# A change to a kernel

A Trainium2 kernel in Tile. Each change is traced through the code before it is run; then its result is given, and at the end why.

## The inputs

From the reference program:

~~~python
D_MODEL = 1024
BATCH = 1
SEQ = 256
DEPTH = 2
HEAD_DIM = 64
NSA_Q_HEADS = 6
NSA_KV_HEADS = 2
NSA_HPG = NSA_Q_HEADS // NSA_KV_HEADS
NSA_WIDTH = NSA_Q_HEADS * HEAD_DIM
N_BRANCH = 3
NSA_KV_COLS = N_BRANCH * 2 * NSA_KV_HEADS * HEAD_DIM
CMP_BLOCK = 32
CMP_STRIDE = 16
CMP_HIDDEN = 64
SEL_BLOCK = 64
SEL_TOP_N = 16
WINDOW = 512
FORCE_SCORE = 1.0e4
GLA_HEADS = 6
GLA_DK = 32
GLA_DV = 64
GLA_WIDTH = GLA_HEADS * GLA_DV
GLA_GATE_RANK = 16
GLA_GATE_NORM = 16.0
GLA_CHUNK = 64
POOL_WINDOWS = (2, 4, 8, 16)
POOL_GROUPS = 4
POOL_GROUP = 64
POOL_WIDTH = POOL_GROUPS * POOL_GROUP
MIX_WIDTH = NSA_WIDTH + GLA_WIDTH + POOL_WIDTH
SPLIT_SIZES = (NSA_WIDTH, NSA_KV_COLS, NSA_Q_HEADS * N_BRANCH,
               GLA_HEADS * GLA_DK, GLA_HEADS * GLA_DK, GLA_WIDTH, GLA_GATE_RANK, GLA_WIDTH,
               POOL_WIDTH)
P_IN = sum(SPLIT_SIZES)
D_FF = 4 * D_MODEL
ROPE_THETA = 500000.0
ROPE_DIM = HEAD_DIM // 4
Q_BLOCK = 128
SEL_Q_BLOCK = 32
LN_EPS = 1e-5
CONV_A = 4
def setup_inputs(seed=0):
    out = dict(first_inputs(seed))
    for name, value in second_inputs(seed + 1).items():
        if name != "x":
            out[name + "_2"] = value
    return out
def setup_inputs(seed=0):
    import zlib
    import numpy as np
    out = dict(_drawn_inputs(seed))
    spreads = {}
    factors = {'gla_b_gate': 8.0,
     'gla_norm_g': 8.0,
     'pool_scale': 8.0,
     'l0_lru_b_a_2': 39.829,
     'l0_lru_b_x_2': 8.0,
     'l0_ffn_conv_b_2': 5.399,
     'l1_ssm_conv_b_2': 7.753,
     'l1_ffn_conv_b_2': 8.0,
     'cmp_pos': 4.088}
    for name, (base, spread) in spreads.items():
        noise = np.random.default_rng([zlib.crc32(name.encode()), seed]).standard_normal(out[name].shape)
        drawn = base * np.exp(spread * noise) if base else spread * noise
        out[name] = __import__('jax').numpy.asarray(drawn.astype(out[name].dtype))
    for name, factor in factors.items():
        out[name] = (out[name] * factor).astype(out[name].dtype)
    return out
~~~

## The kernel

This version passes the check below. Parts that the changes do not touch are left out, as marked.

~~~python
from contextlib import ExitStack
import numpy as np
import concourse.bass as bass
import concourse.tile as tile
from concourse import mybir
F32 = mybir.dt.float32
F32R = mybir.dt.float32r
U32 = mybir.dt.uint32
AF = mybir.ActivationFunctionType
OP = mybir.AluOpType
AX = mybir.AxisListType
PSUM = bass.MemoryType.PSUM
# ... lines 13 to 49 left out
def prep1(i, add, vec):
    x = np.asarray(i["x"])[0]
    add("xT", _row_chunks(x.T, 8)[0])
    for l in range(L):
# ... lines 54 to 86 left out
        for n in ("ln1_g", "ln1_b", "ln2_g", "ln2_b"):
            vec(f"{n}{l}", _cols(np.asarray(i[n])[l]))
def consts1(add):
    add("ident", np.eye(128, dtype=np.float32))
    p = np.arange(128)
    add("ones", np.ones((128, 128), np.float32))
# ... lines 93 to 108 left out
    rst = np.ones((64, 768), np.float32)
# ... lines 110 to 140 left out
            yield from all_("bina", 640)
            for n in ("bin", "bouta", "boutx", "boutb"):
                yield from all_(n)
        yield from all_(f"fupa{l}")
        yield from all_(f"fupb{l}")
        for m in range(8):
            yield f"fdna{l}", m, 1024
            if m % 2 == 0:
                yield f"fdnb{l}", m // 2, 768
class Kern:
    def __init__(self, ctx, tc, a, vecs, nvec):
        self.ctx, self.tc, self.nc, self.a, self.vecs = ctx, tc, tc.nc, a, vecs
        E = ctx.enter_context
        self.const = E(tc.tile_pool(name="const", bufs=1))
        self.wraw = E(tc.tile_pool(name="wraw", bufs=3))
        self.whl = E(tc.tile_pool(name="whl", bufs=6))
        self.pp = E(tc.tile_pool(name="pp", bufs=1, space=PSUM))
        self.gi = 0
        self.nvec = nvec
        self.epst = {}
        self.order, self.raws = weights(a), []
    def tables(self, name, behind=None):
        with self.tc.issue_after(behind.ins) if behind else ExitStack():
            self.nc.scalar.preload_act_table_set(name)
    def eps(self, v):
        if v not in self.epst:
            t = self.const.tile([128, 1], F32, name=f"c{len(self.epst)}")
            self.nc.vector.memset(t, v)
            self.epst[v] = t
        return self.epst[v]
    def cload(self, name, pool=None, eng=None):
        ap = self.a[name]
        t = (pool or self.const).tile(list(ap.shape), F32, name=name)
        (eng or self.nc.sync).dma_start(t, ap)
        return t
    def v(self, name, k=0, p=128):
        o = self.vecs[name] + k
        return self.vec[0:p, o:o + 1]
    BANKS = {"mm": 2, "a": 2, "b": 1, "c": 1, "d": 2}
    GEMM = ("mm", "mm", "a", "a", "b", "c")
    def bank(self, tag="d"):
        return self.pp.tile([128, 512], F32, tag=tag, bufs=self.BANKS[tag], name=tag)
    def mbank(self):
        return self.bank("mm")
    def gbank(self):
        self.gi += 1
        return self.bank(self.GEMM[self.gi % len(self.GEMM)])
    def wchunk(self, ap, piece=1024):
        key, out = self.ready
        assert key == (ap.tensor.name, ap.offset, piece), (key, ap.tensor.name, ap.offset, piece)
        self.advance()
        return out
    def fetch(self):
        nxt = next(self.order, None)
        if nxt:
            name, i, piece = nxt
            ap = self.a[name][i]
            n = ap.shape[-1]
            raw = self.wraw.tile([128, 2048], F32, tag="raw", name="raw")
            self.dma = self.nc.sync.dma_start(raw[:, :n], ap)
            self.raws.append(((ap.tensor.name, ap.offset, piece), raw, n, piece))
    def advance(self):
        nc = self.nc
        if not self.raws:
            return
        key, raw, n, piece = self.raws.pop(0)
        out = []
        for s in range(0, n, piece):
            h = self.whl.tile([128, 1024], F32R, tag="wh", name="wh")[:, :piece]
            l = self.whl.tile([128, 1024], F32R, tag="wl", name="wl")[:, :piece]
            nc.scalar.activation(h, raw[:, s:s + piece], AF.Copy)
            nc.vector.tensor_tensor(l, raw[:, s:s + piece], h, op=OP.subtract)
            out.append((h, l))
        self.ready = key, out
        self.fetch()
    def warm(self, n, x, behind=None):
        with self.tc.issue_after(behind.ins) if behind else ExitStack():
            d = self.bank()
            for _ in range(n):
                self.nc.tensor.matmul(d[:, 0:128], lhsT=x, rhs=x, start=True, stop=True)
    def mm3(self, out, lh, ll, rh, rl, first, last, **kw):
        mm = self.nc.tensor.matmul
        mm(out, lhsT=lh, rhs=rh, start=first, stop=False, **kw)
        mm(out, lhsT=lh, rhs=rl, start=False, stop=False, **kw)
        self.pe = mm(out, lhsT=ll, rhs=rh, start=False, stop=last, **kw)
    def pair(self, f):
        with self.tc.issue_after(f(1).ins):
            f(0)
    def split(self, xh, xl, x):
        self.nc.scalar.activation(xh, x, AF.Copy)
        self.nc.vector.tensor_tensor(xl, x, xh, op=OP.subtract)
    def layernorm(self, pool, h, g, b, xh, xl, after=None, nd=7):
        nc = self.nc
        V, A = nc.vector, nc.scalar
        nt = lambda name: pool.tile([128, 272], F32, name=name, tag=name, bufs=1)[:, :256]
        z0 = nt("z0")
        csb = pool.tile([128, 272], F32R, name="c", tag="u", bufs=2)[:, :256]
        acc = pool.tile([128, 512], F32, name="acc2", tag="acc2", bufs=1)
        state = {}
        if xh is not None:
            gb = view(self.vec, self.vecs[g], [[1, 8], [8, 2]])
            assert self.vecs[b] == self.vecs[g] + 8
            self.split(*(x[:, :, 256:258] for x in self.X), gb)
        def first(k, y):
            if k == 0:
                V.scalar_tensor_tensor(z0, h[:, 0], ALPHA, y, op0=OP.mult, op1=OP.add)
                cp = self.bank()
                nc.tensor.matmul(cp[:, :256], lhsT=self.ones, rhs=z0, start=True, stop=True)
                A.activation(csb, cp[:, :256], AF.Copy, scale=1.0 / 128)
                V.tensor_tensor(h[:, 0], z0, csb, op=OP.subtract)
            else:
                V.scalar_tensor_tensor(h[:, k], h[:, k], ALPHA, y, op0=OP.mult, op1=OP.add)
        def shift(o):
            nc.tensor.matmul(o, lhsT=self.minus, rhs=csb, start=False, stop=True)
        def add(k, y):
            V.tensor_tensor(h[:, k], y, h[:, k], op=OP.add)
        def head():
            st = state["st"]
            m, m2, rs = nt("m"), nt("z0"), nt("rs")
            self.mrs = m, rs
            A.activation(m2, st[:, 0:256], AF.Square, scale=1.0 / D)
            V.scalar_tensor_tensor(m2, st[:, 256:512], 1.0 / D, m2, op0=OP.mult, op1=OP.subtract)
            A.activation(m, st[:, 0:256], AF.Copy, scale=1.0 / D)
            A.activation(m2, m2, AF.Ln, bias=self.eps(LN_EPS))
            A.activation(rs, m2, AF.Exp, scale=-0.5)
            for k in range(3):
                V.tensor_tensor(h[:, k], h[:, k], m, op=OP.subtract)
        def stats(k):
            if xh is not None:
                A.activation(xh[:, k], h[:, k], AF.Copy, scale=self.v(g, k))
                V.scalar_tensor_tensor(xl[:, k], h[:, k], self.v(g, k), xh[:, k], op0=OP.mult, op1=OP.subtract)
            sq = pool.tile([128, 272], F32, name="sq", tag="sq", bufs=3)[:, :256]
            A.activation(sq, h[:, k], AF.Square)
            if k == 0:
                state["sq"] = sq
            elif k == 1:
                V.tensor_tensor(acc[:, 0:256], h[:, 0], h[:, 1], op=OP.add)
                V.tensor_tensor(acc[:, 256:512], state["sq"], sq, op=OP.add)
            elif k < nd:
                V.tensor_tensor(acc[:, 0:256], acc[:, 0:256], h[:, k], op=OP.add)
                V.tensor_tensor(acc[:, 256:512], acc[:, 256:512], sq, op=OP.add)
            else:
                mm = nc.tensor.matmul
                if k == nd:
                    state["st"] = self.bank()
                    mm(state["st"], lhsT=self.ones, rhs=acc, start=True, stop=False, skip_group_check=True)
                st = state["st"]
                mm(st[:, 0:256], lhsT=self.ones, rhs=h[:, k], start=False, stop=k == 7, skip_group_check=True)
                last = mm(st[:, 256:512], lhsT=self.ones, rhs=sq, start=False, stop=k == 7, skip_group_check=True)
                if k == 7:
                    if xh is None:
                        self.warm(WARM, self.ones, last)
                    head()
        def finish():
            m, rs = self.mrs
            for k in range(8):
                V.scalar_tensor_tensor(h[:, k], h[:, k], self.v(g, k), rs, op0=OP.mult, op1=OP.mult)
                if xh is not None:
                    A.activation(xh[:, k], h[:, k], AF.Identity, bias=self.v(b, k))
                    V.scalar_tensor_tensor(xl[:, k], h[:, k], self.v(b, k), xh[:, k], op0=OP.add, op1=OP.subtract)
                else:
                    A.activation(h[:, k], h[:, k], AF.Identity, bias=self.v(b, k))
                    after(k)
                if k + 3 < 8:
                    V.tensor_tensor(h[:, k + 3], h[:, k + 3], m, op=OP.subtract)
            if xh is not None:
                for k in range(8):
                    A.activation(h[:, k], h[:, k], AF.Identity, bias=self.v(b, k))
        return first, shift, add, stats, finish
    def gemm_x(self, chunks, normal=False):
        n = 256 if normal else 258
        ps = [self.gbank()[:, :n] for _ in range(4)]
        k = 0
        for c in range(chunks.shape[0]):
            for wh, wl in self.wchunk(chunks[c]):
                for j in range(2):
                    for m in range(4):
                        s = slice(j * 512 + m * 128, j * 512 + m * 128 + 128)
                        self.mm3(ps[m], wh[:, s], wl[:, s], self.X[0][:, k, :n], self.X[1][:, k, :n], k == 0, k == 7)
                    k += 1
        return ps
    def normed(self, ps):
        V, A = self.nc.vector, self.nc.scalar
        m, rs = self.mrs
        w = self.w1.tile([128, 2], F32, name="xw", tag="m2", bufs=4)
        t = self.nrm.tile([128, 272], F32, name="xt", tag="u", bufs=2)[:, :256]
        A.activation(w, ps[:, 256:258], AF.Copy)
        V.scalar_tensor_tensor(t, m, w[:, 0:1], ps[:, 0:256], op0=OP.mult, op1=OP.subtract)
        V.tensor_tensor(t, t, rs, op=OP.mult)
        return t, w[:, 1:2]
    def first_block(self, h, after, late):
        with ExitStack() as c:
            E, tc = c.enter_context, self.tc
            self.c1 = E(tc.tile_pool(name="c1", bufs=1))
            xh, xl = (x[:, :, 0:256] for x in self.X)
            nc = self.nc
            z = self.c1.tile([128, 6, 128], F32, name="azero")
            nc.gpsimd.memset(z, 0.0)
            self.asb = z
            self.warm(10, z[:, 0])
            self.split(xh[:, 0:2], xl[:, 0:2], h[:, 0:2])
            self.advance()
            for k in range(2, 8, 2):
                self.split(xh[:, k:k + 2], xl[:, k:k + 2], h[:, k:k + 2])
            k = {}
            self.vec = self.c1.tile([128, self.nvec[0]], F32, name="vec1")
            nc.sync.dma_start(self.vec, self.a["vec1"])
            self.k1 = k
            def consts(*names):
                for n in names:
                    k[n] = self.cload(n, self.c1)
            self.minus = self.c1.tile([128, 128], F32R, name="minus")
            nc.scalar.activation(self.minus, self.ident, AF.Copy, scale=-1.0)
            self.consts = [lambda: consts("rope"), lambda: consts("ones64", "nmask", "gmask"), late]
            self.S = self.c1.tile([64, 3, 3, 128], F32, name="S")
            nc.gpsimd.memset(self.S, 0.0)
            self.kcb = self.c1.tile([128, 32], F32, name="kcb")
            nc.gpsimd.memset(self.kcb, 0.0)
            self.hxz = self.c1.tile([128, 2, 96], F32, name="hxz")
            nc.gpsimd.memset(self.hxz, 0.0)
            self.cTb = self.c1.tile([96, 3, 128], F32, name="cTb")
            nc.gpsimd.memset(self.cTb, 0.0)
            self.upad = self.c1.tile([128, 2, 272], F32, name="upad")
            nc.gpsimd.memset(self.upad, 0.0)
            finish = None
            for l in range(L):
                with ExitStack() as c2:
                    self.p1 = c2.enter_context(tc.tile_pool(name="p1", bufs=1))
                    self.w1 = c2.enter_context(tc.tile_pool(name="w1", bufs=2))
                    finish = self.mix1(l, h, xh, xl, finish)
                with ExitStack() as c2:
                    self.p1 = c2.enter_context(tc.tile_pool(name="p1f", bufs=1))
                    self.w1 = c2.enter_context(tc.tile_pool(name="w1f", bufs=2))
                    finish = self.ffn1(l, h, xh, xl, after, finish)
            finish()
    def mix1(self, l, h, xh, xl, finish):
        nc, a, p1, w1, k1 = self.nc, self.a, self.p1, self.w1, self.k1
        mm = nc.tensor.matmul
# ... lines 379 to 381 left out
        if l:
            finish()
# ... lines 384 to 403 left out
        def tok(n, evac, hooks={}):
# ... lines 405 to 408 left out
            for i in range(ap.shape[0]):
                pcs = self.wchunk(ap[i], 2 * C)
                for j in range(nk):
# ... lines 412 to 414 left out
                    rh, rl = wh[:, c], wl[:, c]
                    for t in range(2):
                        s = slice(t * 128, t * 128 + 128)
                        mm(ps[t][:, :C], lhsT=xh[:, k, s], rhs=rh, start=k == 0, stop=False)
                        mm(ps[t][:, :C], lhsT=xh[:, k, s], rhs=rl, start=False, stop=False)
                        self.pe = mm(ps[t][:, :C], lhsT=xl[:, k, s], rhs=rh, start=False, stop=k == 7)
# ... lines 421 to 427 left out
        def fm(n, evac, hooks={}):
            (wh, wl), = self.wchunk(a[f"winf{l}"][n])
            ps = self.mbank()[:, :256]
            for k in range(8):
                s = slice(k * 128, k * 128 + 128)
                self.mm3(ps, wh[:, s], wl[:, s], xh[:, k], xl[:, k], k == 0, k == 7)
# ... lines 434 to 513 left out
            for p in range(2):
                b = self.bank()[:, :256]
                mm(b, lhsT=pw[:, p * 128:p * 128 + 128], rhs=pl[:, p], start=True, stop=True)
                t = w1.tile([128, 256], F32, name="pm", tag="og")
                A.activation(t, b, AF.Identity, scale=self.v(f"psc{l}", p))
                self.split(mh[:, p], ml[:, p], t)
        G = []
        def front():
            G.extend(self.gla_front(l, gq, gk, glT, wg2, rst))
            for p in range(2):
                pool(p)
        kT = p1.tile([128, 3, 256], F32, name="kT", tag="kT")
        vcT = p1.tile([128, 256], F32, name="vcT", tag="vcT")
        ksb = p1.tile([128, 2, 6, 64], F32, name="ksb", tag="gos")
        tb = [p1.tile([128, 512], F32, name=f"tb{j}", tag=f"tb{j}")[:, 0:480].rearrange("p (i g n) -> p i g n", g=2, n=15)
              for j in range(2)]
        hx = w1.tile([128, 30], F32, name="hx", tag="hx")
        vc = p1.tile([96, 128], F32, name="vc", tag="vc")
        def blocks():
            to_T(kT, ksb)
            for j, src in enumerate((kT[:, 0], vcT)):
                for par in range(2):
                    for g in range(2):
                        s = slice(g * 64, g * 64 + 64)
                        V.tensor_tensor(tb[j][par * 64:par * 64 + 64, :, g, :],
                                        view(src[s], par, [[2, 16], [16, 15]]),
                                        view(pos[s], j * 32 + par, [[2, 16], [0, 15]]), op=OP.add)
        def hidden():
            hp = self.bank()
            for i in range(16):
                for j in range(2):
                    mm(hp[j * 64:j * 64 + 64, 0:30], lhsT=cw1[:, j, i], rhs=tb[j][:, i].rearrange("p a b -> p (a b)"),
                       start=i == 0, stop=i == 15)
            hu = w1.tile([128, 30], F32, name="hu", tag="hu")
            A.activation(hx, hp[:, 0:30], AF.Copy)
            V.tensor_tensor(hu, hx, hx, op=OP.mult)
            V.tensor_scalar(hu, hu, -2.0 * 0.7978845608028654 * 0.044715, -2.0 * 0.7978845608028654, op0=OP.mult, op1=OP.add)
            V.tensor_tensor(hu, hu, hx, op=OP.mult)
            V.tensor_scalar(hu, hu, 80.0, None, op0=OP.min)
            self.sigm_from_neg(hu, hu)
            V.tensor_tensor(hx[0:64], hx[0:64], hu[0:64], op=OP.mult)
            for g in range(2):
                b = lambda x: view(x[64:128], g * 15, [[0, 3], [1, 15]])
                V.tensor_tensor(view(self.hxz[64:128], g * 96 + g * 16, [[32, 3], [1, 15]]), b(hx), b(hu), op=OP.mult)
        def compressed():
            cb = self.bank()
            for g in range(2):
                mm(cb[g * 64:g * 64 + 64, 0:15], lhsT=w2[0:64], rhs=hx[0:64, g * 15:g * 15 + 15], start=True, stop=True)
            vb = self.bank()
            for g in range(2):
                mm(vb[0:96, g * 64:g * 64 + 64], lhsT=self.hxz[64:128, g], rhs=w2[64:128], start=True, stop=True)
                A.activation(self.kcb[g * 64:g * 64 + 64, g * 16:g * 16 + 15], cb[g * 64:g * 64 + 64, 0:15], AF.Copy)
            A.activation(vc, vb[0:96, 0:128], AF.Copy)
        vsb = p1.tile([128, 2, 256], F32, name="vsb", tag="vsb")
        gv = p1.tile([128, 2, 384], F32, name="gv", tag="tb")
        gos = p1.tile([128, 3, 256], F32, name="gos", tag="gos")
        tok(3, lambda t, ps: A.activation(gv[:, t], ps[:, :384], AF.Copy), {0: front, 5: lambda: to_T(qT, qsb)})
        tok(0, lambda t, ps: A.activation(ksb[:, t].rearrange("p a b -> p (a b)"), ps[:, :384], AF.Copy),
            {2: pooled, 6: lambda: self.gla_ends(gq, G)})
        rope(ksb)
        gla = self.gla_back(l, G, gv, gos)
        run = lambda *n: lambda: [gla[i]() for i in n]
        fm(0, lambda ps: A.activation(vcT, ps, AF.Copy), {4: run(0)})
        gs = p1.tile([128, 3, 256], F32, name="gs", tag="gy")
        def gate(p, ps):
            og = w1.tile([128, 256], F32, name="og", tag="og")
            A.activation(og, ps, AF.Copy)
            V.tensor_scalar(gs[:, p], og, -1.0, 80.0, op0=OP.mult, op1=OP.min)
            self.sigm_from_neg(gs[:, p], gs[:, p])
            V.scalar_tensor_tensor(gs[:, p], og, self.v(f"ng{l}", p), gs[:, p], op0=OP.mult, op1=OP.mult)
        def gated():
            for p in range(3):
                V.tensor_tensor(gs[:, p], gs[:, p], gos[:, p], op=OP.mult)
                self.split(mh[:, 2 + p], ml[:, 2 + p], gs[:, p])
        fm(4, lambda ps: gate(0, ps), {0: run(1), 4: blocks})
        fm(5, lambda ps: gate(1, ps), {0: run(2), 3: hidden, 6: run(4)})
        fm(6, lambda ps: gate(2, ps), {0: run(3), 2: run(5), 5: compressed})
        nsa = self.nsa(l, qT, kT, vsb, vc, sg, mh, ml)
        step = lambda: next(nsa, None)
        def last_gla():
            gla[6]()
            gated()
        tok(2, lambda t, ps: A.activation(vsb[:, t], ps[:, :256], AF.Copy), {0: last_gla, 2: step, 4: step, 6: step})
        first, shift, add, stats, finish = self.layernorm(self.nrm, h, f"ln1_g{l}", f"ln1_b{l}", xh, xl, nd=6)
        def last(m, o):
            add(m, o)
            stats(m)
        self.gemm(a[f"wouta{l}"], 5, 2, mh[:, 0:5], ml[:, 0:5], first, shift, between=lambda: behind(step))
        for _ in nsa:
            pass
        self.gemm(a[f"woutb{l}"], 3, 4, mh[:, 5:8], ml[:, 5:8], last, bank=self.gbank)
        return finish
    def gemm(self, chunks, nk, per, xh, xl, sink, shift=None, N=256, bank=None, between=None):
        pp = max(d for d in range(1, per + 1) if per % d == 0 and d * nk <= 8)
        m = 0
        for c in range(chunks.shape[0]):
            for wh, wl in self.wchunk(chunks[c], pp * nk * 128):
                for i in range(pp):
                    o = (bank or self.mbank)()[:, :N]
                    for k in range(nk):
                        s = slice((i * nk + k) * 128, (i * nk + k) * 128 + 128)
                        self.mm3(o, wh[:, s], wl[:, s], xh[:, k], xl[:, k], k == 0, k == nk - 1 and not (m and shift))
                        if between and k in (1, 4):
                            between()
                    if m and shift:
                        shift(o)
                    sink(m, o)
                    m += 1
    def ffn1(self, l, h, xh, xl, after, finish):
        nc, a, p1, w1 = self.nc, self.a, self.p1, self.w1
        V, A = nc.vector, nc.scalar
        hh = p1.tile([128, 32, 256], F32R, name="hh", tag="hh")
        hl = p1.tile([128, 32, 256], F32R, name="hl", tag="hl")
        px = self.gemm_x(a[f"wupa{l}"])
        finish()
        def relu2(m, o, **kw):
            r = w1.tile([128, 256], F32, name="r", tag="r")
            v = w1.tile([128, 256], F32, name="v", tag="v")
            A.activation(r, o, AF.Relu, **kw)
            V.tensor_tensor(v, r, r, op=OP.mult)
            self.split(hh[:, m], hl[:, m], v)
        for m in range(4):
            t, b = self.normed(px[m])
            relu2(m, t, scale=-1.0, bias=b)
        self.gemm(a[f"wupb{l}"], 8, 2, xh, xl, lambda m, o: relu2(4 + m, o), bank=self.gbank)
        nxt = (xh, xl) if l < L - 1 else (None, None, after)
        first, shift, add, stats, finish = self.layernorm(self.nrm, h, f"ln2_g{l}", f"ln2_b{l}", *nxt)
        for m in range(8):
            o = self.gbank()[:, :256]
            for half in range(2):
                pcs = self.wchunk(a[f"wdn{l}"][m * 2 + half])
                for j in range(16):
                    k = half * 16 + j
                    wh, wl = pcs[j // 8]
                    s = slice((j % 8) * 128, (j % 8) * 128 + 128)
                    self.mm3(o, wh[:, s], wl[:, s], hh[:, k], hl[:, k], k == 0, k == 31 and not m)
            if m:
                shift(o)
            first(m, o)
            stats(m)
        return finish
    def sigm_from_neg(self, out, nx):
        A = self.nc.scalar
        A.activation(out, nx, AF.Exp)
        A.activation(out, out, AF.Ln, bias=1.0)
        A.activation(out, out, AF.Exp, scale=-1.0)
    def nsa(self, l, qT, kT, vsb, vc, sg, mh, ml):
        nc, p1, w1 = self.nc, self.p1, self.w1
        mm, V, A = nc.tensor.matmul, nc.vector, nc.scalar
        tr = lambda out, in_: nc.tensor.transpose(out, in_, self.ident)
        nm = self.k1["nmask"]
        gp = [slice(g * 64, g * 64 + 64) for g in range(2)]
        qs = [slice(t * 128, t * 128 + 128) for t in range(2)]
        state, o = {}, {}
        def compressed(t):
            P = w1.tile([128, 6, 16], F32, name="pc", tag="pc")
            sc = self.bank("b")
            for h in range(3):
                mm(sc[:, h * 32:h * 32 + 32], lhsT=qT[:, h, qs[t]], rhs=self.kcb, start=True, stop=True)
            V.scalar_tensor_tensor(P, sc[:, 0:96].rearrange("p (s n) -> p s n", n=16), 0.125,
                                   view(nm, 384 + 16 * t, [[0, 6], [1, 16]]), op0=OP.mult, op1=OP.add)
            m = w1.tile([128, 6], F32, name="cm", tag="cm")
            V.tensor_reduce(m, P, axis=AX.X, op=OP.max)
            V.tensor_scalar(m, m, -1.0e25, None, op0=OP.max)
            V.tensor_tensor(P, P, view(m, 0, [[1, 6], [0, 16]]), op=OP.subtract)
            A.activation(P, P, AF.Exp)
            V.tensor_reduce(m, P, axis=AX.X, op=OP.add)
# ... lines 681 to 684 left out
            state["c", t] = P
        def compressed_T(t):
            ct = self.bank("b")
            tr(ct[0:96, 0:128], state["c", t].rearrange("p s n -> p (s n)"))
# ... lines 689 to 691 left out
        def begin(t):
            o[t] = self.bank("c")
            mm(o[t][:, 0:384], lhsT=vc, rhs=self.cTb.rearrange("p h q -> p (h q)"), start=True, stop=False,
               skip_group_check=True)
        def scores(t, h):
# ... lines 697 to 718 left out
            state[t, h] = P
        def transposes(t, h):
            W, nb = 128 * (t + 1), 2 * (t + 1)
            P, PT = state[t, h], []
# ... lines 723 to 737 left out
            state[t, h] = PT
        def outputs(t, h):
            nb, PT = 2 * (t + 1), state[t, h]
            for j in range(nb):
                b, kb = j // (t + 1), j % (t + 1)
                self.pair(lambda g: mm(o[t][gp[g], h * 128:h * 128 + 128],
                                       lhsT=vsb[:, kb, b * 128 + g * 64:b * 128 + g * 64 + 64],
                                       rhs=PT[g][:, j * 128:j * 128 + 128], start=False, stop=j == nb - 1,
                                       skip_group_check=True))
# ... lines 747 to 772 left out
        mm, V, A = nc.tensor.matmul, nc.vector, nc.scalar
# ... lines 774 to 806 left out
    def gla_back(self, l, G, gv, gos):
        nc, p1, w1, k1 = self.nc, self.p1, self.w1, self.k1
        mm, V, A = nc.tensor.matmul, nc.vector, nc.scalar
# ... lines 810 to 838 left out
        def outputs(t):
            q = slice(t * 128, t * 128 + 128)
            o = self.bank()
            for p in range(3):
                c = slice(p * 128, p * 128 + 128)
                for i in range(2):
                    h = 2 * p + i
                    mm(o[i * 64:i * 64 + 64, c], lhsT=gv[:, t, h * 64:h * 64 + 64], rhs=az[:, h], start=p == 0, stop=False,
                       skip_group_check=True)
            for p in range(3):
                for ch in range(2):
                    n = 2 * t + ch
                    if n:
                        mm(o[:, p * 128 + ch * 64:p * 128 + ch * 64 + 64], lhsT=S[:, n - 1, p], rhs=qd[:, p, n * 64:n * 64 + 64],
                           start=False, stop=ch == 1, skip_group_check=True)
            os_ = gos[:, :, q]
            sq = w1.tile([128, 3, 128], F32, name="gsq", tag="gsq", bufs=1)
            A.activation(os_, o[:, 0:384].rearrange("p (a t) -> p a t", a=3), AF.Copy)
            V.tensor_tensor(sq, os_, os_, op=OP.mult)
            sqs[t] = sq
# ... lines 859 to 929 left out
def consts2(add):
# ... lines 931 to 947 left out
    rs = np.ones((128, T2), np.float32)
    rs[:, [0, 16, 144]] = 0
    add("srst", rs)
class Kern2(Kern):
    def run(self, out):
        nc, a, tc = self.nc, self.a, self.tc
        E = self.ctx.enter_context
        st = E(tc.tile_pool(name="st", bufs=1))
        self.nrm = E(tc.tile_pool(name="nrm", bufs=1))
        h = st.tile([128, 8, T2], F32, name="h")
        self.X = [st.tile([128, 8, T2], F32R, name=n) for n in ("xh", "xl")]
# ... lines 959 to 966 left out
        self.ones = self.cload("ones")
        v2 = st.tile([128, self.nvec[1]], F32, name="vec2")
# ... lines 969 to 972 left out
        after, done = self.prenorm(h, lambda k: v2[:, w + k:w + k + 1], 0)
        self.first_block(x, after, late)
# ... lines 975 to 977 left out
        for l in range(2):
            rs = done()
            lo = 0 if l == 0 else 14
            feed, finish = self.postnorm(h, f"mix_post_norm{l}", lo)
            with ExitStack() as c2:
                self.p1 = c2.enter_context(tc.tile_pool(name=f"mx{l}", bufs=1))
                self.w1 = c2.enter_context(tc.tile_pool(name=f"mw{l}", bufs=2))
                (self.griffin if l == 0 else self.mamba)(h, rs, feed)
            after, done = self.prenorm(h, wv(f"ffn_pre_norm{l}"), lo)
            finish(after)
            rs = done()
            lo2 = 0 if l == 0 else 16
            feed, finish = self.postnorm(h, f"ffn_post_norm{l}", lo2)
            with ExitStack() as c2:
                self.p1 = c2.enter_context(tc.tile_pool(name=f"ff{l}", bufs=1))
                self.w1 = c2.enter_context(tc.tile_pool(name=f"fw{l}", bufs=2))
                self.ffn2(l, h, rs, lo, lo2, feed)
            if l == 0:
                after, done = self.prenorm(h, wv("mix_pre_norm1"), 0)
                finish(after)
            else:
                finish(lambda k: nc.sync.dma_start(out[k], h[:, k, 16:T2]))
    def rms_rstd(self, sqs, n, N, warm=False):
        nc = self.nc
        st = self.bank()[:, :N]
        for i, s in enumerate(sqs):
            last = nc.tensor.matmul(st, lhsT=self.ones, rhs=s, start=i == 0, stop=i == len(sqs) - 1)
        if warm:
            self.warm(WARM, self.ones, last)
        rs = self.nrm.tile([128, T2], F32, name="rs", tag="rs", bufs=1)[:, :N]
        nc.scalar.activation(rs, st, AF.Ln, scale=1.0 / n, bias=self.eps(EPS))
        self.last = nc.scalar.activation(rs, rs, AF.Exp, scale=-0.5)
        return rs
    def sumsq(self, state, k, x, N):
        nc = self.nc
        sq = self.nrm.tile([128, T2], F32, name="sq", tag="sq", bufs=3)[:, :N]
        nc.scalar.activation(sq, x, AF.Square)
        if k == 0:
            state["a"] = sq
        elif k < 7:
            acc = state["a"] if k > 1 else self.nrm.tile([128, T2], F32, name="acc", tag="acc", bufs=1)[:, :N]
            nc.vector.tensor_tensor(acc, state["a"], sq, op=OP.add)
            state["a"] = acc
        else:
            state["s"] = [state["a"], sq]
    def prenorm(self, h, w, lo):
        nc = self.nc
        N = T2 - lo
        state = {}
        def after(k):
# ... lines 1028 to 1030 left out
            self.sumsq(state, k, x, N)
        return after, lambda: self.rms_rstd(state["s"], D, N)
    def normalized(self, h, w, rs, lo, z, ks=range(8)):
        N = T2 - lo
        for k in ks:
            u = self.nrm.tile([128, T2], F32, name="u", tag="u", bufs=2)[:, :N]
            self.nc.vector.scalar_tensor_tensor(u, h[:, k, lo:], self.v(w, k), rs, op0=OP.mult, op1=OP.mult)
            self.split(z[0][:, k, lo:], z[1][:, k, lo:], u)
    def scaled(self, o, rs):
        N = o.shape[-1]
# ... lines 1041 to 1043 left out
    def postnorm(self, h, w, lo):
        nc = self.nc
        N = T2 - lo
        y = self.yn
        state = {}
        def feed(k, ps, first=True, last=True):
            if first:
                if last:
                    self.sumsq(state, k, ps, N)
                nc.scalar.activation(y[:, k, :N], ps, AF.Copy, scale=self.v(w, k) if last else 1.0)
            else:
                state["w"] = True
                nc.vector.tensor_tensor(y[:, k, :N], ps, y[:, k, :N], op=OP.add)
                self.sumsq(state, k, y[:, k, :N], N)
        def finish(after):
            rs = self.rms_rstd(state["s"], D, N, True)
            for k in range(8):
                if "w" in state:
# ... lines 1062 to 1065 left out
                after(k)
        return feed, finish
# ... lines 1068 to 1077 left out
    def ffn2(self, l, h, rs, lo, lo2, feed):
# ... lines 1079 to 1082 left out
        X = [x[:, :, lo:] for x in self.X]
        z = [p1.tile([128, 8, T2], F32R, name=f"fz{i}") for i in range(2)]
        Z = [x[:, :, lo:] for x in z]
        self.tables("gelu_apprx_tanh_and_others", self.last)
# ... lines 1087 to 1101 left out
        def gated(j, og, ou):
            g = conv(og, j)
            u = conv(ou, NF + j)
            self.last = A.activation(g, g, AF.Gelu_apprx_tanh)
# ... lines 1106 to 1111 left out
        NU = 13
        for j in range(2, NF):
            if 5 <= j < 13:
                self.normalized(h, f"ffn_pre_norm{l}", rs, lo, z, (j - 5,))
            xh, xl = X if j < NU else Z
            o = []
            for wh, wl in self.wchunk(a[f"fupb{l}"][j - 2]):
                o.append(self.gbank()[:, :N])
                for k in range(8):
                    s = slice(k * 128, k * 128 + 128)
                    self.mm3(o[-1], wh[:, s], wl[:, s], xh[:, k], xl[:, k], k == 0, k == 7)
# ... lines 1123 to 1125 left out
        self.tables("natural_log_exp_and_others", self.last)
# ... lines 1127 to 1142 left out
    def gemm8(self, chunks, xh, xl, N, sink, bank=None, between=None):
        m = 0
        for c in range(chunks.shape[0]):
            for wh, wl in self.wchunk(chunks[c]):
                o = (bank or self.mbank)()[:, :N]
                for k in range(8):
                    s = slice(k * 128, k * 128 + 128)
                    self.mm3(o, wh[:, s], wl[:, s], xh[:, k], xl[:, k], k == 0, k == 7)
# ... lines 1151 to 1154 left out
    def gemm_2(self, chunks, xh, xl, N, sink, between=None):
        pcs = self.wchunk(chunks[0])
        ps = [self.mbank()[:, :N] for _ in range(2)]
        for k in range(8):
            wh, wl = pcs[k // 4]
            for m in range(2):
                s = slice((k % 4) * 256 + m * 128, (k % 4) * 256 + m * 128 + 128)
                self.mm3(ps[m], wh[:, s], wl[:, s], xh[:, k], xl[:, k], k == 0, k == 7)
# ... lines 1163 to 1171 left out
    def softplus(self, x, tmp):
# ... lines 1173 to 1178 left out
        last = A.activation(ln, w, AF.Ln)
# ... lines 1180 to 1182 left out
        return last
    def griffin(self, h, rs, feed):
        nc, a, p1, w1 = self.nc, self.a, self.p1, self.w1
        V, A, mm = nc.vector, nc.scalar, nc.tensor.matmul
        X = self.X
# ... lines 1188 to 1204 left out
        last = self.softplus(sp, p1.tile([128, 4, 8], F32, name="lst"))
# ... lines 1206 to 1212 left out
        with self.tc.issue_after(self.last.ins), self.tc.issue_after(last.ins):
# ... lines 1214 to 1235 left out
        def ev_x(m, o):
            self.conv4(xc[:, m], self.scaled(o, rs), "l", m)
            self.last = lru_gates(m)
# ... lines 1239 to 1246 left out
        def ev_qkv(m, o):
# ... lines 1248 to 1251 left out
            elif m == 1:
# ... lines 1253 to 1264 left out
        qkv = lambda c, **kw: self.gemm8(a["ain"][6 + c:7 + c], *X, T2, lambda m, o: ev_qkv(2 * c + m, o), **kw)
        with self.tc.issue_after(self.last.ins):
            self.tables("natural_log_exp_and_others")
        for c in range(3):
            qkv(c, bank=self.gbank)
            with self.tc.issue_after(self.last.ins):
# ... lines 1271 to 1292 left out
        def attend(blk, hb, par):
# ... lines 1294 to 1329 left out
            def outputs(i0):
                for i in range(i0, i0 + per):
                    for j in range(nb):
                        self.pair(lambda kv: mm(o[KP[kv], i * 128:i * 128 + 128],
                                                lhsT=vA[:, (1 - j, j)[kv] if blk else 0, KP[kv]],
                                                rhs=view(P, 2 * i0 * W + (((i - i0) * 2 + kv) * nb + j) * 128, [[1, 128]]),
                                                start=False, stop=j == nb - 1, skip_group_check=True))
# ... lines 1337 to 1339 left out
            mm(o, lhsT=vM, rhs=PM, start=True, stop=False, skip_group_check=True)
# ... lines 1341 to 1375 left out
        def step():
            with self.tc.issue_after(self.pe.ins), self.tc.issue_after(self.last.ins):
# ... lines 1378 to 1390 left out
    def mamba(self, h, rs, feed):
        nc, a, p1, w1 = self.nc, self.a, self.p1, self.w1
        V, A, mm, tr = nc.vector, nc.scalar, nc.tensor.matmul, nc.tensor.transpose
        X = self.X
        Z = [p1.tile([128, 8, T2], F32R, name=f"sz{i}") for i in range(2)]
# ... lines 1396 to 1409 left out
        self.last = self.softplus(dt, w1.tile([128, 4, T2], F32, name="sst_", tag="scsb", bufs=1))
# ... lines 1411 to 1430 left out
        last = p1.tile([128, 32, 2], F32, name="slast")
        nc.sync.dma_start(last.rearrange("p a b -> p (a b)"), bass.AP(tensor=lcd.tensor, offset=lcd.offset, ap=[[0, 128], [1, 64]]))
# ... lines 1433 to 1435 left out
        V.tensor_tensor(w0, last[0:16, :, 0], c0[:, 0:32], op=OP.subtract)
        V.tensor_tensor(wc, last[:, :, 1], cT[:, 0, 0:32], op=OP.subtract)
# ... lines 1438 to 1441 left out
        def silu(dst, x):
            with self.tc.issue_after(self.last.ins):
# ... lines 1444 to 1449 left out
        def ends():
            A.activation(w0, w0, AF.Exp)
            A.activation(wc, wc, AF.Exp)
            A.activation(dec, last[:, :, 1], AF.Exp)
            V.tensor_tensor(w0, w0, c0[:, 32:64], op=OP.mult)
            V.tensor_tensor(wc, wc, cT[:, 0, 32:64], op=OP.mult)
        def decays(g):
# ... lines 1457 to 1461 left out
            with self.tc.issue_after(self.last.ins if g == 1 else self.silus[-1].ins):
# ... lines 1463 to 1478 left out
                self.last = A.activation(W0, W0, AF.Exp)
            if g:
                self.tables("silu_and_others", self.last)
            self.decay.append((W, W0, e2))
        NORM = range(4, 12)
        def group(g):
# ... lines 1485 to 1490 left out
            def sink(m, o):
# ... lines 1492 to 1495 left out
                elif m == 1:
                    conv_silu(C, o, 24 + g)
                elif m < 4:
# ... lines 1499 to 1525 left out
        def ssd(g, B, C, x, zz, yb, W, W0, e2):
# ... lines 1527 to 1561 left out
            st = self.bank("c")
            pv = w1.tile([128, 2, 4, 64], F32, name="spv", tag="spv", bufs=1)
            mm(st[:, 0:256], lhsT=bt[0:16, 0:128], rhs=xw0.rearrange("p h d -> p (h d)"), start=True, stop=True)
            mm(st[:, 256:512], lhsT=bt[:, 128:256], rhs=xw.rearrange("p h d -> p (h d)"), start=True, stop=True)
            s4 = st.rearrange("p (c h d) -> p c h d", c=2, h=4)
# ... lines 1567 to 1595 left out
            sq = [self.nrm.tile([128, T2], F32, name="sq", tag="sq", bufs=3) for _ in range(2)]
            for j in range(2):
                A.activation(sq[j][:, lo:], yb[:, j, lo:], AF.Square)
            yield
            ss = self.bank("b")[:, lo:T2]
            for j in range(2):
                mm(ss, lhsT=self.ones, rhs=sq[j][:, lo:], start=j == 0, stop=j == 1)
# ... lines 1603 to 1620 left out
        self.tables("silu_and_others", self.last)
# ... lines 1622 to 1650 left out
    inputs = {k: np.asarray(v) for k, v in inputs.items()}
# ... lines 1652 to 1660 left out
~~~

## The check

Each version is built for the chip and then run in the instruction-level simulator with its race detector on. The run must end, and the outputs must be finite and agree with the reference within bounds. A version can fail by a data race, a semaphore race, a deadlock, NaN or inf, wrong values, a read of memory that it has not written, or a refusal by the build. The simulator fills memory that was never written with NaN and refuses most reads of bytes that still belong to an earlier tile. Tile gives a tile its slot at its first write; tiles of one tag take their slots in the order in which the code first writes them, while other ready work may be reordered; a deadlock over slots is found when the kernel is built.

## Change 1, to the kernel above

~~~diff
--- before.py
+++ after.py
@@ -221,7 +221,7 @@
     def mm3(self, out, lh, ll, rh, rl, first, last, **kw):
         mm = self.nc.tensor.matmul
         mm(out, lhsT=lh, rhs=rh, start=first, stop=False, **kw)
-        mm(out, lhsT=lh, rhs=rl, start=False, stop=False, **kw)
+        mm(out, lhsT=lh, rhs=rl.bitcast(F32), start=False, stop=False, **kw)
         self.pe = mm(out, lhsT=ll, rhs=rh, start=False, stop=last, **kw)
     def pair(self, f):
         with self.tc.issue_after(f(1).ins):
~~~

### Trace

1. The diff has one hunk, in `Kern.mm3`. The second matmul's moving operand changes from `rl` to `rl.bitcast(F32)`. Its output slice, stationary operand `lh`, start and stop flags and `**kw` are unchanged. No pool, tag, semaphore, bank, shape or loop index changes.

2. The element types that reach `mm3` come first. In `advance`, `h` and `l` are both `self.whl.tile([128, 1024], F32R, ...)`, so `wh` and `wl` are F32R. `self.X` is `[st.tile([128, 8, T2], F32R, name=n) for n in ("xh", "xl")]`. In `ffn1`, `hh` and `hl` are F32R. In `ffn2`, `z` is F32R, and so is `Z` in `mamba`. The allocation of `mh`/`ml` is in a left-out part. In the printed callers, then, `lh`, `ll`, `rh` and `rl` are F32R on entry.

3. First trip by hand, `fm` with k=0: `s` is 0..128 and `rl` is `xl[:, 0]`, 128 partitions by 256 columns of F32R. Matmul one is F32R by F32R with start=True. Matmul two is now `lhsT` F32R with `rhs` F32. Matmul three is `lhsT=wl` F32R with `rhs=xh` F32R. A middle trip, k=4, gives the same mix with start=False. On the last trip, k=7, only the third matmul takes stop=True. Every call therefore issues one matmul whose two operands carry different types.

4. Does the bitcast move any bytes or change the shape? Both types are 4 bytes wide, so 256 columns stay 256 and the offset stays a multiple of 4. The 258-column form in `gemm_x` (`self.X[1][:, k, :n]`) also keeps its count. The alignment question ends there, because element size is unchanged.

5. Are the bytes written before they are read under the new view? `split` writes `xl` with `V.tensor_tensor(xl, x, xh, op=OP.subtract)`. The view names the same tile, so the dependency on that write is tracked as it was for `rl`. No unwritten byte is added.

6. Would the values suffer if the instruction ran? `rl` holds the residual, already written through an F32R output. Reading those same 4 bytes as F32 keeps the number, or keeps it more exactly. The product `lh` by `rl` is a correction term, so wrong values do not follow from the view itself.

7. PSUM: the second matmul still has start=False into the same bank and columns. The page on PSUM in the Trainium skill says that such a matmul adds where the written bits are set, and the first matmul sets them over the same output. The accumulation group is unaffected, and the output is still fp32.

8. Is a matmul with an F32R stationary and an F32 moving operand legal? F32R and F32 are distinct types to the builder: `mybir.dt.float32r` against `mybir.dt.float32`. The Trainium skill's DMA page points the same way, since a float32r destination counts as a cast even from a float32 source. The two types also select different matmul forms, and for both of them the matmul loads its own weights. One instruction therefore has to serve a stationary operand of one form and a moving operand of the other.

9. Does any printed line already mix them? `shift` uses `self.minus` (F32R) with `csb` (F32R). `first` uses `self.ones` with `z0`, both F32, and `stats` uses `self.ones` with `acc`, `h` or `sq`, all F32. `outputs` in `nsa` uses `vsb`, F32; its `PT` is made in left-out lines. `hidden` uses `tb`, F32, with `cw1`, loaded in left-out lines. The fully printed pairs match, and the kernel gives `minus` its own F32R copy of `ident` exactly where the partner is F32R. That is consistent with a matching rule but does not prove one. The Trainium skill does not state the rule.

10. If such a check exists, when is it met? `mm3` is traced while the kernel is being built, at its first call inside `mix1`. A refusal would come before any simulated instruction. Races and slots likely stay as before: the only other effect could be a longer matmul, and Tile adds the waits that the data needs whatever the duration.

11. Weighing: bytes, writers, PSUM bits and ordering all close. What remains is the mixed pair `lhsT=lh` (F32R) with `rhs=rl.bitcast(F32)`, which occurs in every `mm3` call. The forecast is that the build refuses this operand pairing at the first `mm3`. The doubt is that the builder might treat both as one 4-byte float family, in which case the version would pass.

Verdict before the run: the build refuses it (chance of passing: 24 in 100).

### Result

The version was refused by the build.

~~~text
AssertionError: matmul: lhsT has dtype dt.float32r and rhs dt.float32; when either input is float32 or float32r both must have the same dtype (the compiler back end fails NEFF generation with NCC_IBIR034 "Mixing of 32-bit and non-32-bit Matmult inputs not supported"); tensor_copy one operand into a tile of the other's dtype
  line 370, in first_block: finish = self.mix1(l, h, xh, xl, finish)
  line 381, in mix1: ps = self.gemm_x(a[f"winx{l}"], l == 0)
  line 319, in gemm_x: self.mm3(ps[m], wh[:, s], wl[:, s], self.X[0][:, k, :n], self.X[1][:, k, :n], k == 0, k == 7)
  line 224, in mm3: mm(out, lhsT=lh, rhs=rl.bitcast(F32), start=False, stop=False, **kw)
~~~

## Trying a fix

Steps 8 and 11 found it: the message names line 224, the second matmul of `mm3`, with `lhsT` float32r and `rhs` float32, reached from `gemm_x`. A repair must give `lh` the F32 view too, which keeps the F32 read of `rl`.

~~~diff
--- before.py
+++ after.py
@@ -222,5 +222,5 @@
         mm = self.nc.tensor.matmul
         mm(out, lhsT=lh, rhs=rh, start=first, stop=False, **kw)
-        mm(out, lhsT=lh, rhs=rl.bitcast(F32), start=False, stop=False, **kw)
+        mm(out, lhsT=lh.bitcast(F32), rhs=rl.bitcast(F32), start=False, stop=False, **kw)
         self.pe = mm(out, lhsT=ll, rhs=rh, start=False, stop=last, **kw)
     def pair(self, f):
~~~

Both operands of the second matmul are now F32 views of 4-byte elements, so shapes, offsets and tracked tiles stay the same and the dtype rule is met. The first and third matmuls stay F32R pairs. The new risk is an accumulation group that mixes F32R and F32 matmuls, or a caller in a left-out part that passes another type. Both go to fp32 PSUM with unchanged flags, so a pass is likely. Chance of passing: 88 in 100.

The patched version passed the check.

The pass confirms that float32 views on both sides satisfy the build, and that an accumulation group mixing float32 and float32r matmuls stays within the bounds; the patched version was not run on a chip. The patch cures the fault for the check and keeps the F32 read of `rl`. The F32 view of `lh` is not the only possible repair, as the try's word "must" suggests: the message itself names a `tensor_copy` of one operand into a tile of the other's dtype. It gives up only the F32R read of `lh` in that matmul and adds no ordering. The printed code shows no other such pair.

## Why change 1 failed

The rule that decides comes from the message: when either matmul input is float32 or float32r, both must have the same dtype. Before the change these lines were protected because `mm3` passed its operands on with the types of their tiles, and the printed tiles behind them are all F32R.

On a chip. The build refuses this version, so no program exists and nothing reaches a chip.

The trace in hindsight. The forecast was right, and by the true cause. Steps 2, 3 and 8 hold and decide the case: the printed operands enter `mm3` as F32R, the change mixes the pair, and its legality is the open question. Step 10 places the first `mm3` call inside `mix1`; the stack confirms it, by way of `gemm_x`, whose call there stands in a left-out line.

The rule itself was inferred: step 9 admits that the matching pairs do not prove it. The message settles that doubt, and also step 11's, that F32 and F32R might count as one family. The reasoning of steps 6 and 7 could not be run in the mixed form. The patched version ran with the same view of `rl` and a float32 view of `lh`, and its values and accumulation passed, which agrees with both steps.

To carry over. When a change alters the dtype of one matmul operand, by a bitcast or otherwise, check the dtype of the other operand: the builder requires both to be the same if either is float32 or float32r, even where the bytes and shapes are unchanged.
